# A change to a kernel

A Trainium2 kernel in raw Bass. Each change is traced through the code before it is run; then its result is given, and at the end why.

## The inputs

From the reference program:

~~~python
D_MODEL = 1024
BATCH = 1
SEQ = 512
DEPTH = 2
RET_WIDTH = D_MODEL // 2
RET_HEAD_DIM = 64
RET_HEADS = RET_WIDTH // RET_HEAD_DIM
DIFF_WIDTH = D_MODEL - RET_WIDTH
DIFF_HEAD_DIM = 64
DIFF_V_DIM = 2 * DIFF_HEAD_DIM
DIFF_HEADS = DIFF_WIDTH // DIFF_V_DIM
MIX_WIDTH = RET_WIDTH + DIFF_WIDTH
D_IN_PROJ = 4 * RET_WIDTH + 3 * DIFF_WIDTH
D_FF = -(-8 * D_MODEL // (3 * 256)) * 256
CHUNK = 128
Q_BLOCK = 128
EPS = 1e-6
CTX_LEN = 256
GRID_W = 64
N_MIXERS = 3
HEAD_DIM = 64
N_HEADS = D_MODEL // HEAD_DIM
N_KV_HEADS = max(1, N_HEADS // 4)
NA_WIN_H = 8
NA_WIN_W = 16
NA_QCOLS = 16
NA_KCOLS = NA_QCOLS + NA_WIN_W
SWA_RADIUS = 128
ROPE_THETA = 10000.0
D_FF_2 = ((8 * D_MODEL // 3 + 127) // 128) * 128
CONV_W = 3
RMS_EPS = 1e-6
NEG_INF = -1e30
N_LAYERS_NA = (DEPTH + N_MIXERS - 1) // N_MIXERS
N_LAYERS_SWA = (DEPTH + N_MIXERS - 2) // N_MIXERS
N_LAYERS_GA = (DEPTH + N_MIXERS - 3) // N_MIXERS
_drawn_inputs = setup_inputs
def setup_inputs(seed=0):
    out = dict(first_inputs(seed))
    for name, value in second_inputs(seed + 1).items():
        if name != "x":
            out[name + "_2"] = value
    return out
def setup_inputs(seed=0):
    import zlib
    import numpy as np
    out = dict(_drawn_inputs(seed))
    spreads = {}
    factors = {'ret_norm_g': 4.442,
     'dq_norm_g': 4.166,
     'dk_norm_g': 4.032,
     'lambda_q1': 2.861,
     'diff_norm_g': 3.921,
     'ffn_norm_g': 2.939,
     'ctx_2': 3.268,
     'b_mod_2': 3.475,
     'g_attn_2': 8.0,
     'g_ffn_2': 8.0,
     'na_g_q_2': 8.0,
     'na_g_k_2': 8.0,
     'na_rpb_2': 8.0,
     'swa_g_q_2': 8.0,
     'swa_g_k_2': 21.518,
     'swa_sink_2': 8.0,
     'ffn_conv_b_2': 8.0}
    for name, (base, spread) in spreads.items():
        noise = np.random.default_rng([zlib.crc32(name.encode()), seed]).standard_normal(out[name].shape)
        drawn = base * np.exp(spread * noise) if base else spread * noise
        out[name] = jnp.asarray(drawn.astype(out[name].dtype))
    for name, factor in factors.items():
        out[name] = (out[name] * factor).astype(out[name].dtype)
    return out
~~~

## The kernel

This version passes the check below. Parts that the changes do not touch are left out, as marked.

~~~python
from contextlib import ExitStack
import concourse.bass as bass
from concourse import mybir
import numpy as np
P = 128
D = 1024
KT = D // P
S = 512
C = 256
T2 = S + C
DEPTH = 2
HD = 64
D_FF = 2816
FT = D_FF // P
FH = FT // 2
# ... lines 16 to 21 left out
CTX_AT = S + 2
ACTW = CTX_AT + C
# ... lines 24 to 40 left out
MOD_UNITS = 2 * DEPTH * 48
BEGUN = 1
# ... lines 43 to 52 left out
def schedule():
    phases, count = [], {"unit": 0, "norm": 0, "hn": 0, "glu": 0, "conv": 0, "h": 0, "h_pool": 0, "h_dve": 0}
    def add(kind, **kw):
        kw.update(kind=kind, **{k + "0": v for k, v in count.items()})
# ... lines 57 to 65 left out
    def proj(weight, first, units, T, tile0, func="copy"):
# ... lines 67 to 72 left out
    def resid(weight, first, T, gate, K):
        add("resid", weight=weight, first=first, units=KT, T=T, gate=gate, K=K)
        count["unit"] += KT
    def hidden(kind, weight, first, T, layer, half):
        add(kind, weight=weight, first=first, units=2 * FH, T=T, layer=layer, half=half, K=KT)
        count["unit"] += 2 * FH
        count[kind] += FH
    for l in range(DEPTH):
# ... lines 81 to 84 left out
        add("retention", layer=l)
        add("diff", layer=l)
        add("fin1", layer=l)
# ... lines 88 to 90 left out
        for half in range(2):
            hidden("glu", "w_gu", 44 * l + 22 * half, S, l, half)
            resid("w_down", 16 * l + 8 * half, S, None, FH)
# ... lines 94 to 96 left out
    add("na")
    add("fin2", T=T2)
# ... lines 99 to 101 left out
    for half in range(2):
        hidden("conv", "w_up2", 22 * half, T2, 0, half)
        resid("w_down2", 8 * half, T2, (0, 5), FH)
# ... lines 105 to 108 left out
    add("swa")
    add("fin2", T=S)
# ... lines 111 to 113 left out
    for half in range(2):
        hidden("conv", "w_up2", 44 + 22 * half, S, 1, half)
        resid("w_down2", 16 + 8 * half, S, (1, 5), FH)
    add("end")
    for ph, after in zip(phases, phases[1:]):
# ... lines 119 to 123 left out
    for n, ph in enumerate(phases):
# ... lines 125 to 140 left out
def build(nc, d, out):
    phases = schedule()
    total_units = phases[-1]["unit0"]
    with ExitStack() as stack:
# ... lines 145 to 156 left out
        def sb(name, shape, dt=F32):
            t = at(top[0], shape, dt, name)
            top[0] += nbytes(shape)
            return t
# ... lines 161 to 170 left out
        xT = sb("xT", [P, KT, T2])
        h_at = top[0]
        h_hi = sb("h_hi", [P, KT, T2], F32R)
        h_lo = sb("h_lo", [P, KT, T2], F32R)
        h_size = top[0] - h_at
        w_raw = [sb(f"w_raw{i}", [P, UNIT]) for i in range(2)]
        w_hi = [sb(f"w_hi{i}", [P, UNIT], F32R) for i in range(2)]
        w_lo = [sb(f"w_lo{i}", [P, UNIT], F32R) for i in range(2)]
        small = sb("small", [P, NSMALL])
        mats = sb("mats", [P, 5, P])
        mod = sb("mod", [P, DEPTH, 6, KT, 2])
        gs = sb("gs", [P, DEPTH, 2, KT, 2])
        mod_sum = sb("mod_sum", [P, 2])
        zero1 = sb("zero1", [P, 1])
        eps1 = sb("eps1", [P, 1])
# ... lines 186 to 191 stand in the diff
        top[0] += wide_size
        temp_at = top[0]
        temp_size = 4 * nbytes([P, 4 + ACTW])
        top[0] += temp_size
        assert top[0] <= nc.sbuf_usable_end, (top[0], nc.sbuf_usable_end)
        wide = Area(wide_at, wide_size)
        proj = wide("proj", [P, 24, T2])
        proj1 = at(wide_at, [P, 28, S], F32, "proj1")
        wide = Area(wide_at, wide_size)
        a_hi = wide("a_hi", [P, FH, ACTW], F32R)
        a_lo = wide("a_lo", [P, FH, ACTW], F32R)
        wide = Area(wide_at, wide_size)
        b_hi = wide("b_hi", [P, FH, S], F32R)
        b_lo = wide("b_lo", [P, FH, S], F32R)
# ... lines 206 to 208 left out
        lam_vec = wide("lam_vec", [P, DEPTH * 4, HD])
        lam_prod = wide("lam_prod", [P, HD])
        wide = Area(wide_at + nbytes([P, 28, S]), wide_size - nbytes([P, 28, S]))
        mod_w = wide("mod_w", [P, D])
        mod_junk = wide("mod_junk", [P, D])
        silu_c = wide("silu_c", [P, 2, D])
        temp = Area(temp_at, temp_size)
        u_pad = [temp(f"u_pad{i}", [P, 4 + ACTW]) for i in range(2)]
        conv_y = [temp(f"conv_y{i}", [P, ACTW]) for i in range(2)]
# ... lines 218 to 273 left out
        acc_free = sem("acc_free")
# ... lines 275 to 285 left out
        a_lo_ready = sem("a_lo_ready")
        conv_step, conv_gate, conv_hi = sem("conv_step"), sem("conv_gate"), sem("conv_hi")
        conv_zero, glu_hi = sem("conv_zero"), sem("glu_hi")
# ... lines 289 to 316 left out
        def pairs(eng, ph, body, peel=False):
# ... lines 318 to 326 left out
        def dyn(i):
            return bass.ds(i, 1)
# ... lines 329 to 336 left out
        def _(sp):
            sp.wait_ge(x_in[2], 16)
            def weights(ph):
                u0 = ph["unit0"]
                def body(i, first):
                    for par in range(2):
                        if not first:
                            sp.wait_ge(w_lo_ready, i * 2 + (u0 + par - 1))
                        sp.dma_start(w_raw[par][:, 0:ph["K"] * P].rearrange("p (a n) -> p a n", a=1),
                                     d[ph["weight"]][bass.ds(i * 2 + (ph["first"] + par), 1)].rearrange(
                                         "a p n -> p a n")).then_inc(w_loaded[par], 16)
                    if u0 < MOD_UNITS:
                        if not first:
                            sp.wait_ge(mod_step, i * 2 + u0)
                        sp.dma_start(mod_w[:].rearrange("p (a n) -> p a n", a=1),
                                     d["w_mod"][bass.ds(i + u0 // 2, 1)].rearrange("a p n -> p a n")
                                     ).then_inc(mod_loaded, 16)
# ... lines 354 to 382 left out
            for k in range(KT):
                sp.wait_ge(acc_free, total_units - KT + k + 1)
# ... lines 385 to 387 left out
        def _(pool):
            def split(ph):
                u0, cols = ph["unit0"], ph["K"] * P
                def body(i, first):
                    for par in range(2):
                        pool.wait_ge(w_hi_ready, i * 2 + (u0 + par + 1))
                        pool.tensor_tensor(w_lo[par][:, 0:cols], w_raw[par][:, 0:cols],
                                           w_hi[par][:, 0:cols].bitcast(F32), ALU.subtract).then_inc(w_lo_ready, 1)
                pairs(pool, ph, body)
            def na_bias(ph):
                q = sems["n"]
                pool.wait_ge(tab["na"], 16)
                def tables(j, first):
                    pool.wait_ge(rpb_loaded, j * 16 + 16)
                    for hd in range(2):
                        if not first:
                            pool.wait_ge(q["biased"], BEGUN + j * 12 + (6 * hd + 4 - 12))
                        for kind, off in enumerate((16, 8, 0)):
                            strip = n_rpb[:, hd, :].rearrange("p (r u) -> p r u", u=48)
                            pool.tensor_tensor(
# ... lines 408 to 410 left out
                                ALU.add).then_inc(q["bias"], 1)
# ... lines 412 to 414 left out
            def rope(ph):
                pool.wait_ge(tab["rope"], 32)
                for n in range(ROPE_TILES):
# ... lines 418 to 420 left out
                    pool.tensor_tensor(s_t2[n % 2][:], proj[:, n, 0:S], s_cos[:], ALU.mult).then_inc(rope_b, 1)
# ... lines 422 to 440 left out
        def _(pe):
            def tile_ready(ph, k):
                if ph["K"] == FH:
                    pe.wait_ge(a_lo_ready, BEGUN + ph["glu0"] + ph["conv0"] - FH + k + 1)
                elif ph["fresh"]:
                    wait_lo(pe, ph["fresh"], k)
            def unit(ph, i, par, first, beside=None):
                u0, K = ph["unit0"], ph["K"]
                hidden = ph["K"] == FH
                hi, lo = (h_hi, h_lo) if not hidden else (b_hi, b_lo) if u0 < MOD_UNITS else (a_hi, a_lo)
                segs = segments(ph["T"], CTX_AT if hidden else S)
                pe.wait_ge(w_lo_ready, i * 2 + (u0 + par + 1))
                if not first:
                    pe.wait_ge(acc_free, i * 2 + (u0 + par - 1))
# ... lines 455 to 479 left out
            def plain_units(ph):
                def body(i, first):
                    for par in range(2):
                        unit(ph, i, par, first)
# ... lines 484 to 502 left out
            def norm(ph):
                n0, segs = ph["norm0"], segments(ph["T"])
# ... lines 505 to 513 left out
                else:
                    pe.wait_ge(n_added, KT * n0)
                    add_up(n_sum_sq, True, False)
                    pe.wait_ge(n_sq_ready, KT * n0 + KT)
                    add_up(n_sq[1], False, True).then_inc(n_sum, 1)
            def retention(ph):
                q = sems["r"]
                l = ph["layer"]
                pe.wait_ge(acc_free, ph["unit0"])
# ... lines 523 to 627 left out
            def na(ph):
                q = sems["n"]
                with pe.Fori(0, 8) as j:
                    pe.wait_ge(q["staged_act"], j * 1 + 1)
                    pe.wait_ge(q["staged_dve"], j * 2 + 1)
                    def turn_v():
                        pe.wait_ge(q["staged_dve"], j * 2 + 2)
                        pe.wait_ge(q["kept"], BEGUN + j * 12)
                        pe.wait_ge(acc_free, ph["unit0"])
# ... lines 637 to 692 left out
            def swa(ph):
                pe.wait_ge(acc_free, ph["unit0"])
# ... lines 695 to 704 left out
                def score(s):
# ... lines 706 to 708 left out
                    lo, hi = max(b - 1, 0) * P, min(b + 2, 4) * P
# ... lines 710 to 777 left out
        def _(act):
# ... lines 779 to 786 left out
            def row(ap):
                return ap.rearrange("p (a n) -> p a n", a=1)
            def hi_part(par, loads, K):
                act.wait_ge(w_loaded[par], loads)
                act.activation(w_hi[par][:, 0:K * P], w_raw[par][:, 0:K * P], ACT.Copy).then_inc(w_hi_ready, 1)
            def setup():
                act.wait_ge(loaded, N_INPUTS)
                act.activation(silu_c[:], silu_c[:], ACT.Silu).then_inc(silu_c_ready, 1)
                act.activation(lgam[:, 0:DEPTH * 16], col("decay", 0, DEPTH * 16), ACT.Exp).then_inc(lam_exp, 1)
# ... lines 796 to 798 left out
            def units_of(ph, body, peel=0):
                n, u0 = ph["units"] // 2, ph["unit0"]
                k_next = next((p["K"] for p in phases if p.get("weight") and p["unit0"] == u0 + 2 * n), None)
                same = n if k_next == ph["K"] else n - 1
                def pair(i, K):
                    def split(par):
                        if K is not None:
                            hi_part(par, i * 16 + (8 * u0 + 32), K)
                    body(i, split)
                peel = max(peel, same if same == 1 else 0)
                for i in range(min(peel, n)):
                    pair(i, ph["K"] if i < same else k_next)
                if same > peel:
                    with act.Fori(peel, same) as i:
                        pair(i, ph["K"])
                if same < n and n > peel:
                    pair(n - 1, k_next)
            def resid(ph):
                T, n0 = ph["norm_T"], ph["norm0"]
                if T == T2:
                    act.wait_ge(ctx_in, 16)
                def body(i, split):
                    for par in range(2):
                        act.wait_ge(mm_done, i * 2 + (ph["unit0"] + par + 1))
                        split(par)
                        if T is not None:
                            act.wait_ge(acc_free, i * 2 + (ph["unit0"] + par + 1))
                            if not (isinstance(i, int) and i == 0):
                                act.wait_ge(n_added, i * 2 + (KT * (n0 - 1) + par))
                            act.activation(row(n_sq[par][:, 0:T]), xT[:, bass.ds(i * 2 + par, 1), 0:T],
                                           ACT.Square).then_inc(n_sq_ready, 1)
                units_of(ph, body, peel=0 if T is None else 1)
            def norm(ph):
                n0, T = ph["norm0"], ph["T"]
                if n0 == 0:
# ... lines 834 to 840 left out
                else:
                    act.activation(stats[:, 20:21], eps1[:], ACT.Sqrt).then_inc(table_in, 1)
                    act.wait_ge(table_in, n0)
                    act.wait_ge(mm_done, ph["unit0"])
                act.wait_ge(n_sum, 8 + n0)
                act.activation(n_rstd[:, 0:T], sums[0][:, 0:T], ACT.Sqrt, bias=eps1[:]).then_inc(n_std, 1)
                for k in range(KT):
                    act.wait_ge(n_xn_ready, KT * n0 + k + 1)
                    if ph["block"] == 1 or k in POOL_TILES["norm"]:
                        act.activation(h_hi[:, k, 0:T], n_xn[k % 4][:, 0:T], ACT.Copy).then_inc(h_hi_ready, 1)
# ... lines 851 to 856 left out
            def take_out(ph):
                def body(i, split):
                    for par in range(2):
                        act.wait_ge(mm_done, i * 2 + (ph["unit0"] + par + 1))
                        dst = proj1 if ph["T"] == S and ph["weight"] == "w_in" else proj
                        if ph["weight"] == "na_qkv":
                            act.activation(by_columns(proj[:, bass.ds(i * 2 + (ph["tile0"] + par), 1), 0:S]),
                                           from_rows(acc[par][:, 0:S]), ACT.Copy)
                            act.activation(proj[:, bass.ds(i * 2 + (ph["tile0"] + par), 1), S:T2],
                                           row(acc[par][:, S:T2]), ACT.Copy).then_inc(acc_free, 1)
                            split(par)
                            continue
                        act.activation(dst[:, bass.ds(i * 2 + (ph["tile0"] + par), 1), 0:ph["T"]],
                                       row(acc[par][:, 0:ph["T"]]),
                                       ACT.Silu if ph["func"] == "silu" else ACT.Copy).then_inc(acc_free, 1)
                        split(par)
                units_of(ph, body)
            def head_norm(ph):
                T, h0 = ph["T"], ph["hn0"]
                dst = proj1 if ph["weight"] == "w_in" else proj
                def square(i, par):
                    act.wait_ge(acc_free, i * 2 + (ph["unit0"] + par + 1))
                    act.activation(row(hn_sq[par][:, 0:T]), dst[:, bass.ds(i * 2 + (ph["tile0"] + par), 1), 0:T],
                                   ACT.Square).then_inc(hn_sq_ready, 1)
                def root(i, par):
                    act.wait_ge(hn_sum, i * 2 + (h0 + par + 1))
                    if isinstance(i, int):
# ... lines 884 to 887 left out
                def body(i, split):
                    for par in range(2):
                        act.wait_ge(mm_done, i * 2 + (ph["unit0"] + par + 1))
                        split(par)
                        square(i, par)
                        if par:
                            root(i, 0)
                        elif not (isinstance(i, int) and i == 0):
                            root(i - 1, 1)
                units_of(ph, body, peel=1 if h0 else 2)
                root(ph["units"] // 2 - 1, 1)
            def glu(ph):
                act.wait_ge(acc_free, ph["unit0"])
                def body(f, split):
                    act.wait_ge(mm_done, f * 2 + (ph["unit0"] + 1))
                    split(0)
                    act.activation(glu_g[:], acc[0][:, 0:S], ACT.Silu).then_inc(acc_free, 1)
                    act.wait_ge(mm_done, f * 2 + (ph["unit0"] + 2))
                    split(1)
                    act.wait_ge(acc_free, f * 2 + (ph["unit0"] + 2))
                    act.activation(b_hi[:, dyn(f), :], row(glu_a[:]), ACT.Copy).then_inc(glu_hi, 1)
                units_of(ph, body)
            def conv(ph):
# ... lines 911 to 929 stand in the diff
                    act.wait_ge(q["scored"], scored)
                    act.activation(row(r_q[:]), proj1[:, bass.ds(j + 8, 1), :], ACT.Copy).then_inc(q["staged_act"], 1)
                def mask(j, hd):
                    act.wait_ge(q["mask_arg"], BEGUN + j * 4 + (20 * l + 2 * hd + 2))
                    act.activation(r_mask[hd][:], r_mask[hd][:], ACT.Exp).then_inc(q["bias"], 1)
                stage(0, BEGUN + 32 * l)
                mask(0, 0)
                mask(0, 1)
                with act.Fori(0, 4) as j:
                    act.wait_ge(q["v_turned"], BEGUN + j + (4 * l + 1))
                    act.wait_ge(q["summed"], BEGUN + j * 8 + 32 * l)
                    act.activation(r_vs[:].rearrange("p t n -> p (t n)"), bank(0), ACT.Copy).then_inc(q["v_kept"], 1)
                    mask(j + 1, 0)
                    stage(j + 1, BEGUN + j * 8 + (32 * l + 8))
                    mask(j + 1, 1)
            def diff(ph):
# ... lines 946 to 955 left out
                def keep(j, b):
# ... lines 957 to 959 left out
                    act.activation(d_aT[:, :, b * P:b * P + P], bank(b % 2).rearrange("p (t n) -> p t n", n=P),
                                   ACT.Copy).then_inc(q["kept"], 1)
                def stage(j, scored):
                    act.wait_ge(q["scored"], scored)
                    act.activation(row(d_q[:]), proj1[:, dyn(j), :], ACT.Copy).then_inc(q["staged_act"], 1)
                def head(j, first):
                    act.wait_ge(q["biased"], BEGUN + j * 8 + 32 * l)
                    act.activation(d_bias[:], d_dist[:], ACT.Copy, scale=dcol("slope", j)).then_inc(q["bias"], 1)
# ... lines 968 to 971 left out
                    act.activation(row(f_sq[0][:]), proj1[:, bass.ds(j + 8, 1), :], ACT.Square
# ... lines 973 to 981 left out
                    act.activation(d_vs[:].rearrange("p t n -> p (t n)"), bank(0), ACT.Copy).then_inc(q["v_kept"], 1)
# ... lines 983 to 992 left out
                with act.Fori(1, 4) as j:
# ... lines 994 to 998 left out
            def fin1(ph):
# ... lines 1000 to 1009 left out
                def hi(k):
                    act.wait_ge(f_y_ready, 12 * l + _f_y(k))
                    act.activation(h_hi[:, k, 0:S], proj1[:, 8 + k if k < 4 else k - 4, :], ACT.Copy
                                   ).then_inc(h_hi_ready, 1)
                act.wait_ge(sems["d"]["evacuated"], BEGUN + 4 * (l + 1))
                square(4)
                hi(0)
                square(5)
                root(4)
                hi(1)
                square(6)
                root(5)
                hi(2)
                square(7)
                root(6)
                hi(3)
                root(7)
                for k in range(4, 8):
                    hi(k)
            def na(ph):
                q = sems["n"]
                def stage(j, scored):
                    act.wait_ge(q["scored"], scored)
                    act.activation(row(n_q[:]), proj[:, dyn(j), :], ACT.Copy).then_inc(q["staged_act"], 1)
                stage(0, BEGUN)
                with act.Fori(0, 8) as j:
# ... lines 1036 to 1049 left out
                    def keep(t):
# ... lines 1051 to 1054 left out
                        act.activation(n_pT[t % 2][:, 0:w], bank(t % 2, w), ACT.Copy).then_inc(q["kept"], 1)
# ... lines 1056 to 1092 left out
            def fin2(ph):
# ... lines 1094 to 1098 left out
                for n in range(8):
                    act.activation(h_hi[:, n, 0:ph["T"]], proj[:, n, 0:ph["T"]], ACT.Copy).then_inc(h_hi_ready, 1)
# ... lines 1101 to 1134 left out
        def _(dve):
            def row(ap):
                return ap.rearrange("p (a n) -> p a n", a=1)
# ... lines 1138 to 1140 left out
            dve.memset(lgam[:, DEPTH * 16:], 0.0).then_inc(ready, 1)
            dve.wait_ge(ready, 3)
            def setup():
                dve.wait_ge(loaded, N_INPUTS)
                for l in range(DEPTH):
                    for m in range(2):
# ... lines 1147 to 1149 left out
                        dve.tensor_tensor_reduce(lam_prod[:], lam_vec[:, 4 * l + 2 * m, :], lam_vec[:, 4 * l + 2 * m + 1, :],
                                                 1.0, 0.0, ALU.mult, ALU.add, lam[:, n:n + 1]).then_inc(lam_step, 1)
# ... lines 1152 to 1161 left out
                dve.tensor_scalar(col("g_na", 0, 8), col("g_na", 0, 8), HD ** -0.5, None, ALU.mult).then_inc(lam_step, 1)
                dve.tensor_scalar(col("g_swa", 0, 8), col("g_swa", 0, 8), HD ** -0.5, None, ALU.mult).then_inc(lam_step, 1)
                dve.tensor_scalar(lgam[:], lgam[:], -1.0, None, ALU.mult).then_inc(lam_step, 1)
# ... lines 1165 to 1184 left out
            def modulation_end():
                dve.wait_ge(mod_kept, DEPTH * 48)
                dve.tensor_tensor(mod[:].rearrange("p l s k c -> p (l s k c)"),
                                  mod[:].rearrange("p l s k c -> p (l s k c)"),
                                  col("b_mod", 0, DEPTH * 96), ALU.add).then_inc(mod_ready, 1)
                dve.wait_ge(mod_ready, 1)
                for l in range(DEPTH):
                    for w, name in enumerate(("g2_attn", "g2_ffn")):
                        dve.scalar_tensor_tensor(
                            out=gs[:, l, w].rearrange("p k c -> p (k c)"),
                            in0=mod[:, l, 1 + 3 * w].rearrange("p k c -> p (k c)"), scalar=1.0,
                            in1=col(name, 16 * l, 16), op0=ALU.add, op1=ALU.mult).then_inc(mod_ready, 1)
                dve.wait_ge(mod_ready, 5)
            def norm(ph):
                n0, T, g = ph["norm0"], ph["T"], ph["h0"]
# ... lines 1200 to 1202 left out
                dve.wait_ge(n_std, n0 + 1)
                dve.reciprocal(n_rstd[:, 0:T], n_rstd[:, 0:T]).then_inc(n_recip, 1)
                dve.wait_ge(n_recip, n0 + 1)
                def shift(k, c):
                    return mod[:, ph["layer"], 3 * w_i, k, c:c + 1]
                def normed(k):
                    if k >= 4:
                        wait_lo(dve, ph, k - 4)
                    for to, _, w, c in segments(T):
                        gain = col("g_" + ph["which"], KT * ph["layer"] + k) if ph["block"] == 1 else \
                            gs[:, ph["layer"], w_i, k, c:c + 1]
                        last = dve.scalar_tensor_tensor(
                            out=n_xn[k % 4][:, to:to + w], in0=xT[:, k, to:to + w], scalar=gain,
                            in1=n_rstd[:, to:to + w], op0=ALU.mult, op1=ALU.mult)
                    if ph["block"] == 2 and k in POOL_TILES["norm"]:
                        last.then_inc(n_scaled, 1)
                        dve.wait_ge(n_scaled, 3 * (n0 - 2 * DEPTH) + k // 2)
                        for to, _, w, c in segments(T):
                            last = dve.tensor_scalar(n_xn[k % 4][:, to:to + w], n_xn[k % 4][:, to:to + w],
                                                     shift(k, c), None, ALU.add)
                    last.then_inc(n_xn_ready, 1)
                def lo(k):
                    dve.wait_ge(h_hi_ready, KT * g + k + 1)
                    for to, _, w, c in segments(T):
                        last = dve.scalar_tensor_tensor(
                            out=h_lo[:, k, to:to + w], in0=n_xn[k % 4][:, to:to + w],
                            scalar=zero1[:] if ph["block"] == 1 else shift(k, c),
                            in1=h_hi[:, k, to:to + w].bitcast(F32), op0=ALU.add, op1=ALU.subtract)
                    last.then_inc(h_dve, 1)
                normed(0)
                normed(1)
                lo(0)
                for k in range(1, KT, 2):
# ... lines 1236 to 1239 left out
                    lo(k)
            def head_norm(ph):
                T, h0 = ph["T"], ph["hn0"]
                dst = proj1 if ph["weight"] == "w_in" else proj
                def tile(i, par):
                    return dst[:, bass.ds(i * 2 + (ph["tile0"] + par), 1), 0:T]
                def take(i, par):
                    dve.wait_ge(mm_done, i * 2 + (ph["unit0"] + par + 1))
                    if ph["weight"] == "na_qkv":
                        dve.tensor_copy(by_columns(dst[:, bass.ds(i * 2 + (ph["tile0"] + par), 1), 0:S]),
                                        from_rows(acc[par][:, 0:S]))
                        dve.tensor_copy(dst[:, bass.ds(i * 2 + (ph["tile0"] + par), 1), S:T2],
                                        row(acc[par][:, S:T2])).then_inc(acc_free, 1)
                    else:
                        dve.tensor_copy(tile(i, par), row(acc[par][:, 0:T])).then_inc(acc_free, 1)
                def scale(i, par):
# ... lines 1256 to 1258 left out
                    dve.scalar_tensor_tensor(out=tile(i, par), in0=tile(i, par),
                                             scalar=dcol(ph["gains"][0], i * 2 + (ph["gains"][1] + par)),
                                             in1=row(hn_r[par][:, 0:T]), op0=ALU.mult, op1=ALU.mult
# ... lines 1262 to 1268 left out
                if ph["units"] > 2:
                    with dve.Fori(1, ph["units"] // 2) as i:
# ... lines 1271 to 1277 left out
            def resid(ph):
                T, n0 = ph["norm_T"], ph["norm0"]
                if T == T2:
                    dve.wait_ge(ctx_in, 16)
                if T is not None:
                    dve.wait_ge(a_lo_ready, BEGUN + ph["glu0"] + ph["conv0"])
                    dve.memset(n_sum_sq[:, 0:T], 0.0).then_inc(n_added, 1)
                def body(i, first):
                    if ph["unit0"] < MOD_UNITS:
                        modulation(i, ph["unit0"])
                    for par in range(2):
                        dve.wait_ge(mm_done, i * 2 + (ph["unit0"] + par + 1))
                        for to, _, n, c in segments(ph["T"]):
                            x_ = xT[:, bass.ds(i * 2 + par, 1), to:to + n]
                            if ph["gate"] is None:
                                gate = 1.0
                            else:
                                l, part = ph["gate"]
                                gate = mod[:].rearrange("p l s k c -> p (l s k c)")[
                                    :, bass.ds(i * 4 + (2 * KT * (6 * l + part) + 2 * par + c), 1)]
                            last = dve.scalar_tensor_tensor(out=x_, in0=row(acc[par][:, to:to + n]), scalar=gate,
                                                            in1=x_, op0=ALU.mult, op1=ALU.add)
                        last.then_inc(acc_free, 1)
                        if T is not None and not (isinstance(i, int) and i + par == 0):
                            before = KT * (n0 - 1) + par
                            dve.wait_ge(n_sq_ready, i * 2 + (KT * n0 + par))
                            dve.wait_ge(n_added, i * 2 + before)
                            dve.tensor_tensor(n_sum_sq[:, 0:T], n_sum_sq[:, 0:T], n_sq[1 - par][:, 0:T], ALU.add
                                              ).then_inc(n_added, 1)
                pairs(dve, ph, body, T is not None)
            def glu(ph):
                n0 = ph["glu0"]
                with dve.Fori(0, FH) as f:
                    modulation(f, ph["unit0"])
                    dve.wait_ge(acc_free, f * 2 + (ph["unit0"] + 1))
                    dve.wait_ge(mm_done, f * 2 + (ph["unit0"] + 2))
                    dve.wait_ge(a_lo_ready, BEGUN + f + n0)
                    dve.tensor_tensor(glu_a[:], acc[1][:, 0:S], glu_g[:], ALU.mult).then_inc(acc_free, 1)
                    dve.wait_ge(glu_hi, f + (n0 + 1))
                    dve.tensor_tensor(b_lo[:, bass.ds(f, 1), :], row(glu_a[:]),
                                      b_hi[:, bass.ds(f, 1), :].bitcast(F32), ALU.subtract).then_inc(a_lo_ready, 1)
            def conv(ph):
                n0, T, l = ph["conv0"], ph["T"], ph["layer"]
                W = ACTW if T == T2 else S
# ... lines 1322 to 1351 stand in the diff
                def evacuate(j, hd):
                    half = slice(HD * hd, HD * hd + HD)
                    dve.wait_ge(q["summed"], BEGUN + j * 8 + (32 * l + 4 * hd + 4))
                    dve.tensor_copy(proj1[half, bass.ds(j + 8, 1), :], row(bank(2 + hd)[half, :])
                                    ).then_inc(q["evacuated"], 1)
                def stage_k(j, scored):
                    dve.wait_ge(q["scored"], scored)
                    dve.tensor_scalar(row(r_k[:]), proj1[:, bass.ds(j + 12, 1), :], HD ** -0.5, None, ALU.mult
                                      ).then_inc(q["staged_dve"], 1)
                def stage_v(j, turned):
                    dve.wait_ge(q["v_turned"], turned)
                    dve.tensor_copy(row(r_v[:]), proj1[:, bass.ds(j + 16, 1), :]).then_inc(q["staged_dve"], 1)
                def mask(j, hd, used):
                    lg = [lgam[:, bass.ds(j * 2 + (16 * l + 8 * b + hd), 1)] for b in range(2)]
                    m = 20 * l + 2 * hd
                    dve.wait_ge(q["mask_arg"], BEGUN + j * 4 + m)
                    dve.tensor_scalar(r_tmp[:], r_dpos[:], lg[0], None, ALU.mult).then_inc(q["mask_arg"], 1)
                    dve.wait_ge(q["mask_arg"], BEGUN + j * 4 + (m + 1))
                    dve.wait_ge(q["biased"], used)
                    dve.scalar_tensor_tensor(out=r_mask[hd][:], in0=r_dneg[:], scalar=lg[1], in1=r_tmp[:],
                                             op0=ALU.mult, op1=ALU.add).then_inc(q["mask_arg"], 1)
# ... lines 1373 to 1376 left out
                with dve.Fori(0, 4) as j:
                    for t in range(8):
# ... lines 1379 to 1385 left out
                        dve.tensor_tensor(r_sc[t % 3][:], bank(4 + t % 2),
                                          r_mask[hd][:, (3 - s) * P:(3 - s) * P + S], ALU.mult
# ... lines 1388 to 1396 left out
            def diff(ph):
# ... lines 1398 to 1401 left out
                def bias(j, b):
                    for t in (2 * b, 2 * b + 1):
                        dve.wait_ge(q["bias"], j + (4 * l + 1))
                        dve.wait_ge(q["scored"], BEGUN + j * 8 + (32 * l + t + 1))
                        if isinstance(j, int):
# ... lines 1407 to 1410 left out
                        dve.tensor_tensor_reduce(d_s[t][:], bank(4 + t % 4), d_bias[:, (3 - b) * P:(3 - b) * P + S],
                                                 1.0, NEG, ALU.add, ALU.max,
                                                 stats[:, 4 + t % 4:5 + t % 4]).then_inc(q["biased"], 1)
                        dve.wait_ge(q["biased"], BEGUN + j * 8 + (32 * l + t + 1))
                        dve.tensor_scalar(stats[:, 8 + t % 4:9 + t % 4], stats[:, 4 + t % 4:5 + t % 4],
                                          -1.0, None, ALU.mult).then_inc(q["negmax"], 1)
                def probs(j, b):
# ... lines 1418 to 1424 left out
                    dve.tensor_scalar(stats[:, 18:19], stats[:, 17:18], lam[:, 8 + l:9 + l], None, ALU.mult
                                      ).then_inc(q["recip"], 1)
                    dve.wait_ge(q["recip"], j * 8 + (n + 2))
                    dve.tensor_scalar(d_s[t1][:], d_s[t1][:], stats[:, 18:19], None, ALU.mult
                                      ).then_inc(q["probs"], 1)
                    dve.wait_ge(q["probs"], BEGUN + j * 8 + (n + 1))
                    dve.scalar_tensor_tensor(out=d_s[t0][:], in0=d_s[t0][:], scalar=stats[:, 16:17],
                                             in1=d_s[t1][:], op0=ALU.mult, op1=ALU.subtract
                                             ).then_inc(q["probs"], 1)
                def finish(j):
                    tile = proj1[:, bass.ds(j + 8, 1), :]
# ... lines 1436 to 1438 left out
                    dve.scalar_tensor_tensor(out=tile, in0=tile, scalar=col("g_ret", l), in1=row(f_r[0][:]),
                                             op0=ALU.mult, op1=ALU.mult).then_inc(f_y_ready, 1)
                    dve.wait_ge(f_y_ready, j * 2 + (12 * l + 1))
                    dve.tensor_tensor(tile, tile, proj1[:, bass.ds(j + 24, 1), :], ALU.mult).then_inc(f_y_ready, 1)
                def take_out(j):
                    dve.wait_ge(q["summed"], BEGUN + j + (4 * l + 1))
                    dve.tensor_copy(proj1[:, dyn(j), :], row(bank(2))).then_inc(q["evacuated"], 1)
                def stage_k(j, scored):
                    dve.wait_ge(q["scored"], scored)
                    dve.tensor_copy(row(d_k[:]), proj1[:, bass.ds(j + 4, 1), :]).then_inc(q["staged_dve"], 1)
                def stage_v(j, turned):
                    dve.wait_ge(q["v_turned"], turned)
                    dve.tensor_copy(row(d_v[:]), proj1[:, bass.ds(j + 20, 1), :]).then_inc(q["staged_dve"], 1)
# ... lines 1452 to 1476 left out
            def fin1(ph):
# ... lines 1478 to 1480 left out
                def lo(k):
                    dve.wait_ge(h_hi_ready, KT * ph["h0"] + k + 1)
                    dve.tensor_tensor(h_lo[:, k, 0:S], proj1[:, 8 + k if k < 4 else k - 4, :],
                                      h_hi[:, k, 0:S].bitcast(F32), ALU.subtract).then_inc(h_dve, 1)
                for n in range(4, 8):
# ... lines 1486 to 1489 left out
                    dve.scalar_tensor_tensor(out=tile, in0=tile, scalar=lam[:, 10 + l:11 + l], in1=f_r[n % 2][:],
                                             op0=ALU.mult, op1=ALU.mult).then_inc(f_y_ready, 1)
# ... lines 1492 to 1495 left out
            def fin2(ph):
                for n in range(1, 8, 2):
                    dve.wait_ge(h_hi_ready, KT * ph["h0"] + n + 1)
                    dve.tensor_tensor(h_lo[:, n, 0:ph["T"]], proj[:, n, 0:ph["T"]],
                                      h_hi[:, n, 0:ph["T"]].bitcast(F32), ALU.subtract).then_inc(h_dve, 1)
            def na(ph):
# ... lines 1502 to 1507 left out
                def pair(j, first):
                    dve.wait_ge(q["scored"], BEGUN + j * 12)
                    dve.tensor_copy(row(n_k[:]), proj[:, bass.ds(j + 8, 1), :]).then_inc(q["staged_dve"], 1)
                    dve.wait_ge(q["v_turned"], BEGUN + j)
                    dve.tensor_copy(row(n_v[:]), proj[:, bass.ds(j + 16, 1), :]).then_inc(q["staged_dve"], 1)
                    def bias(t):
# ... lines 1514 to 1523 left out
                        dve.tensor_tensor_reduce(n_s[t % 3][:, 0:w], bank(4 + t % 2, w), table, 1.0, NEG,
                                                 ALU.add, ALU.max, stats[:, t % 3:t % 3 + 1]).then_inc(q["biased"], 1)
                        dve.wait_ge(q["biased"], BEGUN + j * 12 + (t + 1))
                        dve.tensor_scalar(stats[:, 3 + t % 3:4 + t % 3], stats[:, t % 3:t % 3 + 1], -1.0, None,
                                          ALU.mult).then_inc(q["negmax"], 1)
                    def probs(t):
# ... lines 1530 to 1534 left out
                        dve.tensor_scalar(n_s[t % 3][:, 0:w], n_s[t % 3][:, 0:w], stats[:, 9 + t % 3:10 + t % 3],
                                          None, ALU.mult).then_inc(q["probs"], 1)
# ... lines 1537 to 1558 left out
            def rope(ph):
                dve.wait_ge(tab["rope"], 32)
                for n in range(ROPE_TILES):
# ... lines 1562 to 1565 left out
                    dve.tensor_tensor(t1[:], bank(6 + n % 2), s_sin[:], ALU.mult).then_inc(rope_a, 1)
                    dve.wait_ge(rope_a, n + 1)
                    dve.wait_ge(rope_b, n + 1)
                    dve.tensor_tensor(proj[:, n, 0:S], t1[:], s_t2[n % 2][:], ALU.add).then_inc(rope_out, 1)
            def swa(ph):
                dve.tensor_scalar(s_nsink[:], col("sink", 0, 16), -1.0, None, ALU.mult).then_inc(s_sunk, 1)
# ... lines 1572 to 1589 left out
                def probs(s):
# ... lines 1591 to 1594 left out
                    for hd in range(2):
                        dve.tensor_scalar(s_s[s % 3][:, hd, 0:w], s_s[s % 3][:, hd, 0:w], stats[:, at_ + 4 + hd:at_ + 5 + hd],
                                          None, ALU.mult).then_inc(s_probs, 1)
# ... lines 1598 to 1607 left out
            for ph in phases:
# ... lines 1609 to 1625 left out
                elif kind == "conv":
                    conv(ph)
                elif kind == "retention":
                    dve.wait_ge(acc_free, ph["unit0"])
# ... lines 1630 to 1635 left out
                elif kind == "na":
                    dve.wait_ge(acc_free, ph["unit0"])
                    dve.wait_ge(mm_done, ph["unit0"])
                    na(ph)
                elif kind == "swa":
                    dve.wait_ge(acc_free, ph["unit0"])
# ... lines 1642 to 1645 left out
def constants():
# ... lines 1647 to 1654 left out
    mats[:, MEAN1024] = 1 / D
# ... lines 1656 to 1663 left out
    for kind, b in enumerate((0, 1, 3)):
        c = 16 * b + qc
        first = np.clip(c - 8, 0, GRID - 16)
        key = KEY_COL[b] + np.arange(32).reshape(4, 8)
# ... lines 1668 to 1670 left out
    before = np.where(k >= p, 0.0, NEG)
    after = np.where(k <= p, 0.0, NEG)
# ... lines 1673 to 1680 left out
    return dict(dist=f32(strips), mats=f32(mats), na_mask=f32(mask.reshape(P, 3, 2 * P)),
                band=f32(band), rope=f32(rope))
def lay_out(i):
    def units(w):
        L, K, N = w.shape
        return w.reshape(L, K // P, P, N // P, P).transpose(0, 3, 2, 1, 4).reshape(L * N // P, P, K)
    def cols(v):
        return v.reshape(-1, P).T
    def rep(v):
        return np.broadcast_to(v.reshape(1, -1), (P, v.size))
# ... lines 1691 to 1694 left out
    o["x"] = x.T.reshape(KT, P, S).transpose(1, 0, 2)
    o["ctx"] = ctx.T.reshape(KT, P, C).transpose(1, 0, 2)
    w = i["w_in"].reshape(DEPTH, D, 7, 512)
    o["w_in"] = units(np.concatenate([w[:, :, n] for n in (4, 5, 0, 1, 2, 6, 3)], 2))
    o["w_out"] = units(i["w_out"])
    gu = np.stack([i["w_gate"].reshape(DEPTH, D, FT, P), i["w_up"].reshape(DEPTH, D, FT, P)], 3)
    o["w_gu"] = units(gu.reshape(DEPTH, D, 2 * D_FF))
    o["w_down"] = units(i["w_down"].reshape(DEPTH * 2, D_FF // 2, D))
    o["w_mod"] = i["w_mod_2"].transpose(0, 2, 1).reshape(-1, P, D)
    o["c"] = rep(np.stack([i["c_2"][0], i["c_ctx_2"]])).reshape(P, 2, D)
    o["na_qkv"] = units(i["na_w_qkv_2"])
    o["na_o"] = units(i["na_w_o_2"])
    def pair_heads(a, axis):
        shape = a.shape
        a = np.moveaxis(a, axis, 0).reshape(2, 2, 4, HD, -1).transpose(0, 2, 1, 3, 4)
        return np.moveaxis(a.reshape((D,) + tuple(np.delete(shape, axis))), 0, axis)
# ... lines 1711 to 1717 stand in the diff
                   ).reshape(P, DEPTH * 4, HD)
    pad = np.pad(i["na_rpb_2"][0], ((0, 0), (0, 0), (16, 16)))
    r, c, kr, u = np.ogrid[0:ROWS, 0:16, 0:ROWS, 0:48]
    e = pad[:, kr - r + ROWS - 1, u - c + 15]
# ... lines 1722 to 1728 stand in the diff
        "g_attn": cols(i["attn_norm_g"]), "g_ffn": cols(i["ffn_norm_g"]),
        "g_ret": np.concatenate([head(v) for v in i["ret_norm_g"]], 1), "g_diff": i["diff_norm_g"].T,
        "g_dqk": np.concatenate([np.repeat(head(i[n][l]), 4, 1) for l in range(DEPTH)
                                 for n in ("dq_norm_g", "dk_norm_g")], 1),
        "g_na": np.concatenate([np.repeat(head(i[n][0]), 8, 1) for n in ("na_g_q_2", "na_g_k_2")], 1),
        "g_swa": np.concatenate([np.repeat(head(i["swa_g_q_2"][0]), 8, 1),
                                 np.repeat(head(i["swa_g_k_2"][0]), 2, 1)], 1),
        "decay": rep(np.stack([i["ret_decay_fwd"], i["ret_decay_bwd"]], 1)),
        "slope": rep(-(2.0 ** (-8.0 * np.arange(1, 5) / 4)).astype(np.float32)),
        "sink": rep(heads(i["swa_sink_2"][0])), "conv": conv.reshape(P, -1),
        "g2_attn": two(i["g_attn_2"]), "g2_ffn": two(i["g_ffn_2"]), "b_mod": two(i["b_mod_2"]),
    }
    for n, (_, width) in SMALL.items():
        assert s[n].shape == (P, width), (n, s[n].shape, width)
    o["small"] = np.concatenate([s[n] for n in SMALL], 1)
    return o
def kernel(**inputs):
# ... lines 1746 to 1757 left out
    return np.ascontiguousarray(got.transpose(2, 1, 0)).reshape(1, S, D)
~~~

## The check

Each version is built for the chip and then run in the instruction-level simulator with its race detector on. The run must end, and the outputs must be finite and agree with the reference within bounds. A version can fail by a data race, a semaphore race, a deadlock, NaN or inf, wrong values, a read of memory that it has not written, or a refusal by the build. The simulator fills memory that was never written with NaN and refuses most reads of bytes that still belong to an earlier tile. The race detector takes semaphore waits and drains, with what follows from them, as order. Queue order serves between TensorE's matmuls and transposes, except in the row-tile case below; on another engine it does not order a compute instruction's write after an earlier compute instruction's read, whatever the distance. It also counts as data races, when nothing orders them, two engines on one PSUM bank and 32-partition quadrant, reads included; two matmuls from different row tiles of one tiling mode into one bank and quadrant; and two Pool instructions in which different Q7 cores both read or both write the same 16 partitions, the cores being counted from each operand's start partition. A wait on an engine's compute instruction covers its earlier compute instructions. Most reads of SBUF or PSUM bytes last written under another tensor's name are refused, padding included.

## Change 1, to the kernel above

~~~diff
--- before.py
+++ after.py
@@ -186,6 +186,7 @@
         lgam = sb("lgam", [P, DEPTH * 16 + 2])
         lam = sb("lam", [P, 16])
         stats = sb("stats", [P, 24])
+        conv_z = sb("conv_z", [P, ACTW])
         pace = sb("pace", [P, 4])
         wide_at = top[0]
         wide_size = nbytes([P, 24, T2])
@@ -911,19 +912,24 @@
                 n0, T = ph["conv0"], ph["T"]
                 W = ACTW if T == T2 else S
                 act.wait_ge(acc_free, ph["unit0"])
+                def hi(f):
+                    act.wait_ge(conv_step, BEGUN + f * 7 + (7 * n0 + 7))
+                    act.activation(a_hi[:, dyn(f), 0:W], row(conv_z[:, 0:W]), ACT.Copy).then_inc(conv_hi, 1)
                 def body(f, split):
+                    first = isinstance(f, int)
                     for par in range(2):
                         act.wait_ge(mm_done, f * 2 + (ph["unit0"] + par + 1))
                         split(par)
-                        act.wait_ge(conv_step, BEGUN + f * 7 + 7 * n0)
+                        act.wait_ge(conv_step, BEGUN + 7 * n0 if first else BEGUN + f * 7 + (7 * n0 + 3 * par - 4))
                         for to, frm, n, _ in segments(T, CTX_AT):
                             last = act.activation(u_pad[par][:, 2 + frm:2 + frm + n], acc[par][:, to:to + n], ACT.Copy)
                         last.then_inc(acc_free, 1)
-                    act.wait_ge(conv_step, BEGUN + f * 7 + (7 * n0 + 6))
-                    act.activation(conv_y[1][:, 0:W], conv_y[1][:, 0:W], ACT.Silu).then_inc(conv_gate, 1)
-                    act.wait_ge(conv_step, BEGUN + f * 7 + (7 * n0 + 7))
-                    act.activation(a_hi[:, dyn(f), 0:W], row(conv_y[0][:, 0:W]), ACT.Copy).then_inc(conv_hi, 1)
-                units_of(ph, body)
+                        if par == 0 and not first:
+                            hi(f - 1)
+                    act.wait_ge(conv_step, BEGUN + f * 7 + (7 * n0 + 3))
+                    act.activation(conv_y[0][:, 0:W], conv_y[0][:, 0:W], ACT.Silu).then_inc(conv_gate, 1)
+                units_of(ph, body, peel=1)
+                hi(FH - 1)
             def retention(ph):
                 q, l = sems["r"], ph["layer"]
                 def stage(j, scored):
@@ -1322,30 +1328,39 @@
                 for par in range(2):
                     for c in (0, 2 + S, 2 + ACTW):
                         dve.memset(u_pad[par][:, c:c + 2], 0.0).then_inc(conv_zero, 1)
-                with dve.Fori(0, FH) as f:
-                    m = 7 * n0
-                    def tap(par, j):
+                m = 7 * n0
+                def taps(f, par):
+                    def tap(j):
                         return dcol("conv", f * 8 + (((l * FT + ph["half"] * FH) * 2 + par) * 4 + j))
-                    for par in range(2):
-                        for j in range(3):
-                            y, u = conv_y[par][:, 0:W], u_pad[par][:, 1 + j:1 + j + W]
-                            if j == 0:
-                                dve.wait_ge(a_lo_ready, BEGUN + f + (ph["glu0"] + n0))
-                                dve.wait_ge(acc_free, f * 2 + (ph["unit0"] + par + 1))
-                                dve.wait_ge(conv_zero, 6 * (n0 // FH + 1))
-                                dve.tensor_scalar(y, u, tap(par, 0), tap(par, 3), ALU.mult, ALU.add
-                                                  ).then_inc(conv_step, 1)
-                            else:
-                                dve.wait_ge(conv_step, BEGUN + f * 7 + (m + 3 * par + j))
-                                dve.scalar_tensor_tensor(out=y, in0=u, scalar=tap(par, j), in1=y,
-                                                         op0=ALU.mult, op1=ALU.add).then_inc(conv_step, 1)
+                    for j in range(3):
+                        y, u = conv_y[par][:, 0:W], u_pad[par][:, 1 + j:1 + j + W]
+                        if j == 0:
+                            dve.wait_ge(acc_free, f * 2 + (ph["unit0"] + par + 1))
+                            dve.wait_ge(conv_zero, 6 * (n0 // FH + 1))
+                            dve.wait_ge(conv_step, BEGUN + f * 7 + (m + 3 * par))
+                            dve.tensor_scalar(y, u, tap(0), tap(3), ALU.mult, ALU.add).then_inc(conv_step, 1)
+                        else:
+                            dve.wait_ge(conv_step, BEGUN + f * 7 + (m + 3 * par + j))
+                            dve.scalar_tensor_tensor(out=y, in0=u, scalar=tap(j), in1=y,
+                                                     op0=ALU.mult, op1=ALU.add).then_inc(conv_step, 1)
+                def lo(f):
+                    dve.wait_ge(conv_hi, f + (n0 + 1))
+                    dve.tensor_tensor(a_lo[:, bass.ds(f, 1), 0:W], row(conv_z[:, 0:W]),
+                                      a_hi[:, bass.ds(f, 1), 0:W].bitcast(F32), ALU.subtract).then_inc(a_lo_ready, 1)
+                def body(f):
+                    taps(f, 0)
+                    if not isinstance(f, int):
+                        lo(f - 1)
+                    taps(f, 1)
                     dve.wait_ge(conv_gate, f + (n0 + 1))
                     dve.wait_ge(conv_step, BEGUN + f * 7 + (m + 6))
-                    dve.tensor_tensor(conv_y[0][:, 0:W], conv_y[0][:, 0:W], conv_y[1][:, 0:W], ALU.mult
+                    dve.wait_ge(a_lo_ready, BEGUN + f + (ph["glu0"] + n0))
+                    dve.tensor_tensor(conv_z[:, 0:W], conv_y[1][:, 0:W], conv_y[0][:, 0:W], ALU.mult
                                       ).then_inc(conv_step, 1)
-                    dve.wait_ge(conv_hi, f + (n0 + 1))
-                    dve.tensor_tensor(a_lo[:, bass.ds(f, 1), 0:W], row(conv_y[0][:, 0:W]),
-                                      a_hi[:, bass.ds(f, 1), 0:W].bitcast(F32), ALU.subtract).then_inc(a_lo_ready, 1)
+                body(0)
+                with dve.Fori(1, FH) as f:
+                    body(f)
+                lo(FH - 1)
             def retention(ph):
                 q, l = sems["r"], ph["layer"]
                 dve.wait_ge(tab["retention"], 32 * (l + 1))
@@ -1711,7 +1726,7 @@
     sw = i["swa_w_qkv_2"]
     o["swa_qkv"] = units(np.concatenate([pair_heads(sw[:, :, :D], 2), sw[:, :, D:]], 2))
     o["swa_o"] = units(pair_heads(i["swa_w_o_2"], 1))
-    up = i["ffn_w_up_2"].reshape(DEPTH, D, 2, FT, P).transpose(0, 1, 3, 2, 4)
+    up = i["ffn_w_up_2"].reshape(DEPTH, D, 2, FT, P).transpose(0, 1, 3, 2, 4)[:, :, :, ::-1]
     o["w_up2"] = units(up.reshape(DEPTH, D, 2 * D_FF))
     o["w_down2"] = units(i["ffn_w_down_2"].reshape(DEPTH * 2, D_FF // 2, D))
     o["lam"] = rep(np.stack([i[n] for n in ("lambda_q1", "lambda_k1", "lambda_q2", "lambda_k2")], 1)
@@ -1722,7 +1737,7 @@
     e = e.reshape(16, ROWS, 2, 8, ROWS, 48).transpose(0, 2, 1, 3, 4, 5)
     o["rpb"] = e.reshape(8, 2, P, ROWS * 48).transpose(0, 2, 1, 3)
     conv = np.concatenate([i["ffn_conv_w_2"], i["ffn_conv_b_2"][:, None]], 1)
-    conv = conv.reshape(DEPTH, 4, 2, FT, P).transpose(4, 0, 3, 2, 1)
+    conv = conv.reshape(DEPTH, 4, 2, FT, P).transpose(4, 0, 3, 2, 1)[:, :, :, ::-1]
     two = lambda v: np.repeat(cols(v), 2, 1)
     heads = lambda v: v.reshape(2, 2, 4).transpose(0, 2, 1)
     s = {
~~~

### Trace

1. The hunks in order.
 - Setup: `conv_z = sb("conv_z", [P, ACTW])`, with ACTW = 514 + 256 = 770 fp32, so 3080 bytes per partition.
 - ScalarE `conv`: `hi(f)` is moved one tile later and reads `conv_z`. The `u_pad` waits become `3 * par - 4`, the Silu moves to `conv_y[0]`, and `units_of` gets `peel=1`. Semaphores: `mm_done`, `conv_step`, `conv_gate`, `conv_hi`, `acc_free`.
 - VectorE `conv`: split into `taps`, `lo`, `body`. `body(0)` stands outside `Fori(1, FH)`, `lo(f - 1)` comes between the two tap groups, and the product goes to `conv_z`. Semaphores raised: `conv_step`, `a_lo_ready`.
 - `lay_out`: `w_up2` and the conv weights are reversed on one axis.

2. Space. The printed buffers before `wide`:
 - `xT`, `h_hi`, `h_lo` take 3 x 24576 = 73728.
 - The weight buffers, if UNIT is 11 * 128 as the largest K needs, take 33792.
 - `mats`, `mod`, `gs` take 3584, and `wide` and `temp` take 73728 + 12416.

 These come to 197248, with `small` near 3000 more. Lines 161 to 170 and NSMALL are left out, so no total can be formed. Growth is 3104 bytes, and the printed part lies several KiB under the roughly 208 KiB that the Trainium skill's SBUF page gives as usable. Nothing here decides a refusal.

3. Host layout. After `transpose(0, 1, 3, 2, 4)`, `up` is (DEPTH, D, FT, 2, P); `[:, :, :, ::-1]` reverses the axis of size 2. `conv` after `transpose(4, 0, 3, 2, 1)` is (P, DEPTH, FT, 2, 4), and the same slice reverses its axis of size 2. So par 0 is now the former par 1, the half that went through Silu. The Silu is now on `conv_y[0]`, and the tap index `... * 2 + par) * 4 + j` follows the swapped columns. The arithmetic agrees.

4. VectorE counts. Each f gives `conv_step` three from `taps(f, 0)`, three from `taps(f, 1)` and one from the product: 7f+1..3, 7f+4..6, 7f+7 above BEGUN + 7*n0. `lo` adds none. `tap` j=0 waits 7f + 3*par, which is what has been reached by then. For f = 0 the first wait is BEGUN + 7*n0, where the previous phase ended. `body(0)` is an int and skips `lo(-1)`; all later f are loop values and run `lo(f - 1)`, with `lo(10)` after the loop. Eleven `lo` calls are made per phase.

5. `conv_z` reuse. The product at f overwrites what `hi(f-1)` and `lo(f-1)` read. VectorE waits `a_lo_ready >= BEGUN + f + ...`, met by `lo(f-1)`, which itself waited on `conv_hi` for `hi(f-1)`. The first read of `conv_z`, in `hi(0)`, waits for step 7, the product. Both sides are closed provided every `hi` is issued.

6. Which f does ScalarE see? In `units_of`, n = 22 // 2 = 11. The conv phase has K = KT = 8 and is followed by `resid` with K = FH = 11, so `k_next` differs and `same = n - 1 = 10`. With `peel=1`:
 - `for i in range(min(peel, n))` gives the int 0.
 - `act.Fori(1, 10)` gives the loop values 1..9.
 - `if same < n and n > peel: pair(n - 1, k_next)` gives the Python int 10.

 The body says `first = isinstance(f, int)`, which is therefore true at f = 10 as well as at 0. The `resid` body guards against this with `isinstance(i, int) and i == 0`; the new conv body does not.

7. First consequence: the `u_pad` waits at f = 10. The test is `BEGUN + 7 * n0 if first`, already met since the phase began.
 - `u_pad[0]`: its readers are `taps(9, 0)`, steps 64 to 66. ScalarE waited for 7*9 + 3 = 66 before its Silu at f = 9, so that write is ordered.
 - `u_pad[1]`: its readers are `taps(9, 1)`, steps 67 to 69. The proper wait, 7*10 - 1 = 69, is not made. The highest `conv_step` value ScalarE has waited for is 66.

8. Does any other wait order `u_pad[1]`? ScalarE at f = 10, par 1 waits `mm_done` for unit 22. TensorE's printed unit waits are `w_lo_ready` and `acc_free`; `acc_free` in this phase is raised by ScalarE's own copies. `w_lo_ready` comes from Pool, which waits on `w_hi_ready` from ScalarE. SP waits `w_lo_ready`. The modulation work is over: block 1 uses 2 x (28 + 8 + 2 x 30) = 192 units and MOD_UNITS is 192, so VectorE has no step in that chain. Lines 455 to 479 are left out, but nothing printed brings in a VectorE increment from f = 9. So the copy `u_pad[par][:, 2 + frm:...]` at f = 10, par 1 has no order against the reads by `taps(9, 1)`. TensorE's pace may keep them apart in time, but that is not an order; the Trainium skill's overview says engines run in parallel and synchronise only through semaphores.

9. Second consequence: `if par == 0 and not first: hi(f - 1)`. It runs for f = 1..9, giving `hi(0)` to `hi(8)`, nine increments. At f = 10 it is skipped, so `hi(9)` is never issued; `hi(FH - 1)` afterwards is `hi(10)`. On VectorE at f = 10, `lo(9)` waits `conv_hi >= n0 + 10` while the count stands at n0 + 9. ScalarE evacuates `acc[0]` and `acc[1]`, passes step 73 for its Silu, then waits in `hi(10)` for step 77. That needs `taps(10, 1)` and the product, which stand behind `lo(9)`. Neither moves: a hang in the first conv phase on any schedule.

10. Remaining waits. Silu on `conv_y[0]` at f waits 7f + 3, after the last par 0 tap, and VectorE waits `conv_gate` before the product; `taps(f+1, 0)` comes after that product, with step 7f + 7 waited for. For f = 1..9 the `u_pad` waits 7f - 4 and 7f - 1 equal 7(f-1)+3 and 7(f-1)+6, the right readers. The middle trips hold. `conv_z` operands are plain SBUF fp32 on ScalarE and VectorE, which are legal.

11. Weighing. Both faults come from `isinstance(f, int)` being true for the last, peeled-off trip. The unordered overwrite of `u_pad[1]` does not depend on timing as an ordering fact, and ScalarE reaches it before the Silu and the wait in `hi(10)` where it stops for good. The hang is equally certain but comes later in the first conv phase. The forecast is a data race on `u_pad[1]` at f = 10 met first; should the detector not report it at the access, the run would end in the deadlock instead.

Verdict before the run: it fails with a data race (chance of passing: 2 in 100).

### Result

The version failed with a data race.

~~~text
RaceCondition: Single-core race (core 0)
WRITE(u_pad139_87) without proper synchronization with prior op READ(u_pad139_87) which is DVE instruction #2245, but this WRITE is only synchronized with DVE instructions through #2243.
Prior Instruction I-13622 : DVE TensorScalarPtr out=[dt.float32@conv_y141_89_set:[[770, 128], [1, 770]]] in=[dt.float32@u_pad139_87_set+1:[[774, 128], [1, 770]], dt.float32@small10_58_set:R[DVE_tmp_13627][[738, 128], [1, 1]], dt.float32@small10_58_set:R[DVE_tmp_13633][[738, 128], [1, 1]]] op0=AluOpType.mult reverse0=False op1=AluOpType.add reverse1=False apply_transpose=False is_tensor_scalar_addr=False is_scalar_tensor_tensor=False is_tensor_tensor_scan=False negate_second_output=False  update:S[conv_step]++1
Current Instruction I-9871 : ACT Activation wait:S[conv_step]>=1 out=[dt.float32@u_pad139_87_set+2:[[774, 128], [1, 512]]] in=[dt.float32@ps_set+1024:[[4096, 128], [1, 512]], 0, 1, 0] func=ActivationFunctionType.Copy 
~~~

## Trying a fix

Steps 6 and 7 found this fault. The ACT write from ps_set+1024, waiting `conv_step>=1` (BEGUN), is the par 1 copy at f = 10. DVE #2243 is step 66, #2244 `lo(8)`, #2245 the first tap of `taps(9, 1)`. Testing `f == 0` also restores `hi(9)`.

~~~diff
--- before.py
+++ after.py
@@ -917,5 +917,5 @@
                     act.activation(a_hi[:, dyn(f), 0:W], row(conv_z[:, 0:W]), ACT.Copy).then_inc(conv_hi, 1)
                 def body(f, split):
-                    first = isinstance(f, int)
+                    first = isinstance(f, int) and f == 0
                     for par in range(2):
                         act.wait_ge(mm_done, f * 2 + (ph["unit0"] + par + 1))
~~~

At f = 10 the copies now wait for steps 66 and 69 above the phase base, which cover both `u_pad` readers. `hi(9)` is issued, so ScalarE gives eleven `conv_hi` increments and `lo(9)` can proceed. It waits for step 70, whose product needs only `lo(8)`, so no circular wait appears. The patch adds no space. The remaining risk is an unseen use of the shared temporary buffers or a value error hidden by the early stop. Chance of passing: 91 in 100.

The patched version passed the check.

The run confirms that the race is gone and the phase ends; the hang was never seen by itself, and the patched version was not run on a chip. This is a cure that gives up no part of the change. The `u_pad` waits and the `hi` guard could instead each test f, at two places. The forecast's "whose product needs only `lo(8)`" is false: that product also waits `conv_gate` and `taps(9, 1)`. Its conclusion holds.

## Why change 1 failed

The rule is the check's and the Trainium skill's overview page's: engines run independently, and only semaphores order them. Before the change the copy waited `BEGUN + f * 7 + 7 * n0` for every f, peeled or looped, and so covered all seven steps of the previous f.

The second fault has its own rule: a wait for at least a count never ends if the increments that can still be issued do not bring the semaphore to that count. Without `hi(9)`, only the increment of `hi(10)` could complete the count for `lo(9)`, and `hi(10)` waits for step 77, which VectorE reaches only after `lo(9)`.

A chip would be harmed too: nothing in the printed code orders the overwrite, and the missing `hi(9)` leaves `lo(9)` waiting for ever (not run).

The trace in hindsight. The forecast was right. Steps 6 to 8 decided it, and they hold. The result settles the doubt in step 8, which rested partly on left-out TensorE lines: the detector found no other wait that orders the write. The second fault, in step 9, recounts correctly, but the failing run stopped before that hang. The patched version has neither fault. Step 2's space total remained incomplete, but both versions were built and run.

To carry over. When a body uses `isinstance(f, int)` to mean the first trip, check whether the loop helper also peels the last trip with a Python int, and recount that trip's waits and skipped calls.
